# A change to a kernel

A Trainium2 kernel in raw Bass. Each change is traced through the code before it is run; then its result is given, and at the end why.

## The inputs

From the reference program:

~~~python
D_MODEL = 1024
BATCH = 1
SEQ = 512
DEPTH = 2
N_HEADS = 4
HEAD_DIM = D_MODEL // N_HEADS
BLOCK = 128
D_FF = 2816
N_EXPERTS = 8
TOP_K = 2
D_FF_EXPERT = D_FF // 4
PLE_DIM = 256
N_A = DEPTH // 2
N_B = DEPTH - N_A
N_DENSE = (DEPTH + 1) // 2
N_MOE = DEPTH // 2
DEEPNORM_ALPHA = (2.0 * DEPTH) ** 0.25
DEEPNORM_BETA = (8.0 * DEPTH) ** -0.25
FORGET_BIAS_INIT = 2.0
LN_EPS = 1e-5
kernel_name = "yoco_stickbreak_fox_moe_deepnorm"
_drawn_inputs = setup_inputs
def setup_inputs(seed: int = 0) -> dict:
    key = jax.random.key(seed)
    ks = jax.random.split(key, 20)
    d = D_MODEL
    f32 = jnp.float32
    sd = d ** -0.5
    beta = DEEPNORM_BETA
    nrm = lambda k, shape: jax.random.normal(k, shape, f32)
    x = nrm(ks[0], (BATCH, SEQ, d))
    p = nrm(ks[1], (DEPTH, BATCH, SEQ, PLE_DIM))
    qkv_col_scale = jnp.concatenate([jnp.ones((2 * d,), f32), jnp.full((d,), beta, f32)])
    a_w_qkv = nrm(ks[2], (N_A, d, 3 * d)) * sd * qkv_col_scale
    a_w_o = nrm(ks[3], (N_A, d, d)) * sd * beta
    kvf_col_scale = jnp.concatenate([jnp.ones((d,), f32), jnp.full((d,), beta, f32),
                                     jnp.ones((N_HEADS,), f32)])
    kvf_w = nrm(ks[4], (d, 2 * d + N_HEADS)) * sd * kvf_col_scale
    kvf_b_f = FORGET_BIAS_INIT + 0.1 * nrm(ks[5], (N_HEADS,))
    b_w_q = nrm(ks[6], (N_B, d, d)) * sd
    b_w_o = nrm(ks[7], (N_B, d, d)) * sd * beta
    ffn_w_gu = nrm(ks[8], (N_DENSE, d, 2 * D_FF)) * sd
    ffn_w_down = nrm(ks[9], (N_DENSE, D_FF, d)) * (D_FF ** -0.5) * beta
    moe_w_router = nrm(ks[10], (N_MOE, d, N_EXPERTS)) * sd
    moe_w_gu = nrm(ks[11], (N_MOE, N_EXPERTS, d, 2 * D_FF_EXPERT)) * sd
    moe_w_down = nrm(ks[12], (N_MOE, N_EXPERTS, D_FF_EXPERT, d)) * (D_FF_EXPERT ** -0.5) * beta
    ple_w_proj = nrm(ks[13], (DEPTH, PLE_DIM, d)) * (PLE_DIM ** -0.5) * beta
    ple_w_gate = nrm(ks[14], (DEPTH, d, d)) * sd
    ln_g = 1.0 + 0.02 * nrm(ks[15], (DEPTH, 2, d))
    ln_b = 0.02 * nrm(ks[16], (DEPTH, 2, d))
    return {"x": x, "p": p, "a_w_qkv": a_w_qkv, "a_w_o": a_w_o,
            "kvf_w": kvf_w, "kvf_b_f": kvf_b_f, "b_w_q": b_w_q, "b_w_o": b_w_o,
            "ffn_w_gu": ffn_w_gu, "ffn_w_down": ffn_w_down,
            "moe_w_router": moe_w_router, "moe_w_gu": moe_w_gu, "moe_w_down": moe_w_down,
            "ple_w_proj": ple_w_proj, "ple_w_gate": ple_w_gate,
            "ln_g": ln_g, "ln_b": ln_b}
def setup_inputs(seed=0):
    import zlib
    import numpy as np
    out = dict(_drawn_inputs(seed))
    spreads = {}
    factors = {'kvf_b_f': 64.0}
    for name, (base, spread) in spreads.items():
        noise = np.random.default_rng([zlib.crc32(name.encode()), seed]).standard_normal(out[name].shape)
        drawn = base * np.exp(spread * noise) if base else spread * noise
        out[name] = jnp.asarray(drawn.astype(out[name].dtype))
    for name, factor in factors.items():
        out[name] = (out[name] * factor).astype(out[name].dtype)
    return out
~~~

## The kernel

This version passes the check below. Parts that the changes do not touch are left out, as marked.

~~~python
from contextlib import ExitStack
import concourse.bass as bass
from concourse import mybir
F32 = mybir.dt.float32
R32 = mybir.dt.float32r
U32 = mybir.dt.uint32
I32 = mybir.dt.int32
ACT = mybir.ActivationFunctionType
ALU = mybir.AluOpType
AX = mybir.AxisListType
P = 128
SEQ = 512
D = 1024
KD = D // P
TT = SEQ // P
# ... lines 16 to 19 left out
KF = FF // P
NE = 8
FE = 704
FW = 512
FR = FE - FW
KE = -(-FE // P)
FE_LAST = FE - (KE - 1) * P
PD = 256
KP = PD // P
# ... lines 29 to 34 left out
RAW = 4
SPLIT = 2
DEEP = 4
CH = 1536
WID = [SEQ - n * P for n in range(TT)]
OFF = [sum(WID[:n]) for n in range(TT)]
TRI = sum(WID)
PHASES = [
# ... lines 43 to 49 stand in the diff
for _n, (_name, _count, _size) in enumerate(PHASES):
    BASE[_name], SIZE[_name], COUNT[_name] = _at, _size, _count
    NEXT_SIZE[_name] = PHASES[_n + 1][2] if _n + 1 < len(PHASES) else 0
    _at += _count
CHUNKS = _at
assert all(b % RAW == 0 for b in BASE.values())
# ... lines 56 to 69 left out
    return nc.Fori(0, NE, engines=[eng.engine], hint_back_edge=True, head_slot={eng.engine: 0})
L0 = BASE["moe"]
SLOTS = 6
def slot_loads(e, c):
    return (L0 // RAW if c % SLOTS < RAW else 0) + 12 // SLOTS * e + c // SLOTS + 1
# ... lines 75 to 85 stand in the diff
def hidden_tiles(half):
    return slice(0, FW // P) if half == 0 else slice(FW // P, KE)
def out_bank(half, t, n):
    return half * (2 if n <= 2 else 4) + t
def share(t, n):
    return 1 if t < n - 1 else TT - n + 1
DRAINED, _n = {}, 0
for _name in ("q0", "k0", "v0", "o0", "gu", "down", "proj0", "gate0", "q1", "k1", "v1", "o1", "proj1", "turn", "gate1"):
    DRAINED[_name] = _n
    _n += 0 if _name in ("proj0", "proj1", "v0", "v1") else COUNT.get(_name, KD)
OUT_HI, _n = {}, 0
for _name in ("q0", "k0", "gu", "q1", "k1"):
    OUT_HI[_name] = _n
    _n += COUNT[_name]
EARLY = ("q0", "o0", "gu", "gate0", "q1", "o1")
# ... lines 101 to 125 left out
def build(nc, x, p, a_w_qkv, a_w_o, kvf_w, kvf_b_f, b_w_q, b_w_o, ffn_w_gu, ffn_w_down,
          moe_w_router, moe_w_gu, moe_w_down, ple_w_proj, ple_w_gate, ln_g, ln_b, out):
    with ExitStack() as ctx:
# ... lines 129 to 139 left out
        def sem(name):
            return ctx.enter_context(nc.semaphore(name))
        x_exact = sb("x_exact", [P, KD, SEQ])
        work0 = place[0]
        x_hi = sb("x_hi", [P, KD, SEQ], R32)
# ... lines 145 to 148 left out
        ring = raw + [at(f"ring{i}", [P, CH], F32, base + 6 * i * 1024) for i in range(SLOTS - RAW)]
# ... lines 150 to 198 left out
        G = (place[0] + 63) // 64 * 64
        KB = 1024
# ... lines 201 to 217 left out
        he = at("he", [P, TT, KE * P], F32, G + 16 * KB)
# ... lines 219 to 269 left out
        WB = [(m + 1) * P for m in range(TT)]
        OB = [sum(WB[:m]) for m in range(TT)]
        bank = [ctx.enter_context(nc.psum_tensor(f"bank{i}", [P, 512], F32)) for i in range(8)]
        x_dram = nc.dram_tensor("x_dram", (SEQ, D), F32, kind="Internal").ap()
        y_dram = nc.dram_tensor("y_dram", (2 * SEQ + P, D), F32, kind="Internal").ap()
        raw_loaded = [sem(f"raw_loaded{i}") for i in range(SLOTS)]
# ... lines 276 to 283 left out
        chunk_done = sem("chunk_done")
# ... lines 285 to 358 left out
        list_step = sem("list_step")
        list_ready = sem("list_ready")
        indexed = sem("indexed")
        padded = sem("padded")
        packed_moved = sem("packed_moved")
# ... lines 364 to 370 stand in the diff
        xg_hi_ready = sem("xg_hi_ready")
        xg_ready = sem("xg_ready")
        silu_ready = sem("silu_ready")
        he_ready = sem("he_ready")
        he_turned = sem("he_turned")
        het_hi_ready = sem("het_hi_ready")
        het_ready = sem("het_ready")
# ... lines 378 to 405 left out
        def flat(slot, k, n):
            return ring[slot][:, 0:k * n].rearrange("p (k n) -> p k n", k=k)
# ... lines 408 to 411 left out
        def _(sp_eng):
            def slot_free(q, j):
                sp_eng.wait_ge(lo_ready, 4 * q + j - RAW + 1)
            def from_cols(w, col0, k=KD, n=P):
                def step(q, i, j, last):
                    if not isinstance(q, int) or q > 0:
                        slot_free(q, j)
                    sp_eng.dma_start(flat(j, k, n), cols(w, col0 + (RAW * i + j) * n, n)).then_inc(raw_loaded[j], 16)
# ... lines 420 to 429 left out
            def v_step(w, col0):
                wv = w.rearrange("(g k p) n -> g p k n", p=P, g=2)
                def step(q, i, j, last):
                    slot_free(q, j)
                    sp_eng.dma_start(flat(j, 4, 256), wv[j % 2][:, :, bass.ds(col0 + (2 * i + j // 2) * 256, 256)]
                                     ).then_inc(raw_loaded[j], 16)
                return step
            def gu_step(q, i, j, last):
                slot_free(q, j)
                sp_eng.dma_start(flat(j, KD, P), cols(ffn_w_gu[0], (2 * i + j // 2) * P + (j % 2) * FF)
                                 ).then_inc(raw_loaded[j], 16)
            def down_step(q, i, j, last):
                wd = ffn_w_down[0].rearrange("(g k p) n -> g p k n", p=P, g=2)
                slot_free(q, j)
                sp_eng.dma_start(flat(j, KF // 2, P), wd[j % 2][:, :, bass.ds((2 * i + j // 2) * P, P)]
                                 ).then_inc(raw_loaded[j], 16)
# ... lines 446 to 467 left out
            quads(sp_eng, "proj0", from_cols(ple_w_proj[0], 4 * P, KP, P))
# ... lines 469 to 474 left out
            quads(sp_eng, "proj1", from_cols(ple_w_proj[1], 0, KP, 256))
            q0 = BASE["moe"] // RAW
            def raw_free(e, c):
                if c < RAW:
                    sp_eng.wait_ge(lo_ready, L0 - RAW + c + 1)
                elif c < SLOTS:
                    sp_eng.wait_ge(rows_copied, TT)
# ... lines 482 to 503 stand in the diff
                    src = moe_w_down[0][bass.ds(e, 1), r0:r0 + full * P, col:col + 512]
                    s = (8 + c) % SLOTS
                    sp_eng.dma_start(flat(s, 3, 512)[:, 0:full, :], src.rearrange("e (k p) n -> p (e k) n", p=P)
                                     ).then_inc(raw_loaded[s], 16)
                    if c >= 2:
                        src = moe_w_down[0][bass.ds(e, 1), (KE - 1) * P:FE, col:col + 512]
                        sp_eng.dma_start(ring[s][0:FE_LAST, 1024:1536], src.rearrange("e p n -> (e p) n")
                                         ).then_inc(last_loaded[c - 2], 16)
            def load_gate(c):
                if c < SLOTS:
                    raw_free(NE, c)
                else:
                    sp_eng.wait_ge(lo_ready, low_count(NE, c - RAW))
                s = c if c < SLOTS else c - RAW
                rows = ple_w_gate[1][2 * P * (c % RAW):2 * P * (c % RAW + 1), c // RAW * 512:(c // RAW + 1) * 512]
                sp_eng.dma_start(flat(s, 2, 512), rows.rearrange("(k p) n -> p k n", p=P)).then_inc(raw_loaded[s], 16)
# ... lines 520 to 544 left out
        def _(pool):
# ... lines 546 to 557 left out
            for t, op, fill, mult, step in cuts:
                pool.affine_select(out=t[:, :], in_=t[:, :], pattern=[[step, P]], compare_op=op, fill=fill,
                                   base=0, channel_multiplier=mult).then_inc(built, 1)
# ... lines 561 to 577 left out
            def gather_rows(rows, count_e):
                def body(n):
                    for t in range(n):
# ... lines 581 to 583 left out
                        ).then_inc(xg_loaded, 16 * share(t, n))
                by_tiles(pool, count_e, body)
            def gather(e, indexed_to):
                pool.tensor_copy(gather_i[:, :], token_i[:, bass.ds(TT * e, TT)]).then_inc(indexed, 1)
                pool.wait_ge(indexed, indexed_to)
                gather_rows(gather_i, pool.value_load(tiles_i[0:1, bass.ds(e, 1)], min_val=1, max_val=TT))
            def store_rows(e, indexed_to):
                def add_halves(n):
                    if n == 2:
                        y = y_tok[1][0:HALF, :].rearrange("p (k n) -> p k n", n=2 * P)
                        pool.tensor_tensor(y, y, y_rest, ALU.add).then_inc(y_added, 1)
                    else:
                        pool.nop().then_inc(y_added, 1)
                def store(n):
                    for t in range(n):
                        r = HALF if packed(t, n) else P
                        pool.indirect_dma_start(y_dram, bass.IndirectOffsetOnAxis(ap=store_i[0:r, t:t + 1], axis=0),
                                                y_tok[t][0:r, :], None).then_inc(y_stored, 16 * share(t, n))
# ... lines 602 to 624 left out
        def _(pe):
# ... lines 626 to 633 left out
            def expert_weights(e, c):
                pe.wait_ge(lo_ready, low_count(e, c))
# ... lines 636 to 679 left out
            def value_chunk(l, c):
# ... lines 681 to 683 left out
                for t in range(TT):
                    for k in range(4):
                        w, kk = slice(k * 256, (k + 1) * 256), c % 2 * 4 + k
# ... lines 687 to 753 left out
            tiles("q0", x_hi, x_lo, arriving=0, between={3: turn_ln})
            tiles("k0", x_hi, x_lo, ahead=1)
# ... lines 756 to 811 left out
            def down_step(q, i, j, last):
# ... lines 813 to 815 left out
                for k in range(KF // 2):
                    w, kk = slice(k * P, (k + 1) * P), j % 2 * (KF // 2) + k
# ... lines 818 to 938 left out
            def turn_first(e):
                pe.wait_ge(xg_loaded, 16 * TT * e + 16 * TT)
                turn_tile(0).then_inc(first_turned, 1)
            def turn_x(e, count_e):
                def body(n):
                    pe.wait_ge(first_turned, e + 1)
                    pe.nop().then_inc(xg_turned, share(0, n))
                    for t in range(1, n):
                        if t >= 2:
                            pe.wait_ge(xg_ready, TT * e + t - 1)
                        turn_tile(t).then_inc(xg_turned, share(t, n))
                by_tiles(pe, count_e, body)
            q0 = BASE["moe"] // RAW
# ... lines 952 to 971 stand in the diff
                    kk = c // 2 * 3 + k
                    o, m_hi, m_lo = bank[out_bank(c % 2, t, n)][:, :], w_hi[c][:, k * 512:(k + 1) * 512], w_lo[c][:, k * 512:(k + 1) * 512]
                    if packed(t, n):
                        mm = packed_mm(o, het_hi[:, kk, P:2 * P], m_hi, m_lo, kk == 0, kk == KE - 1)
                    else:
                        mm = mm3(o, het_hi[:, kk, t * P:(t + 1) * P], het_lo[:, kk, t * P:(t + 1) * P], m_hi, m_lo,
                                 kk == 0, kk == KE - 1)
                return mm
            def turn_hidden(e, half, n):
# ... lines 981 to 1023 stand in the diff
                        if c == 1:
                            pe.wait_ge(xg_ready, TT * e + 2 * TT)
                        for t in range(n):
                            mm = second_half(t, c, n)
                        mm.then_inc(chunk_done, 1)
                by_tiles(pe, here, body)
            pe.wait_ge(list_ready, 1)
            def turn_all(n):
                for t in range(n):
# ... lines 1033 to 1037 left out
                    if t == 0:
                        mm.then_inc(first_turned, 1)
                        pe.wait_ge(first_turned, 1)
                        pe.nop().then_inc(xg_turned, share(0, n))
                    else:
                        mm.then_inc(xg_turned, share(t, n))
# ... lines 1044 to 1076 left out
        def _(act):
            def split_hi(q, j, n, last64=None):
                act.wait_ge(raw_loaded[j], 16 * (q + 1))
                if not isinstance(q, int) or 4 * q + j >= SPLIT:
                    act.wait_ge(chunk_done, 4 * q + j - 1)
                if last64 is None:
                    act.copy(w_hi[j % 2][:, 0:n], raw[j][:, 0:n]).then_inc(hi_ready, 1)
                else:
                    act.wait_ge(last_loaded[j // 2], last64)
                    act.copy(w_hi[j % 2][:, 0:1024], raw[j][:, 0:1024])
                    act.copy(w_hi[j % 2][0:FE_LAST, 1024:1536], raw[j][0:FE_LAST, 1024:1536]).then_inc(hi_ready, 1)
# ... lines 1088 to 1093 left out
            def deep_ahead(q, i, j):
                if 4 * i + j + DEEP - 1 < COUNT["gate1"]:
                    c = 4 * q + j + DEEP - 1
                    act.wait_ge(raw_loaded[c % RAW], 16 * (c // RAW + 1))
                    act.wait_ge(chunk_done, c + 1 - DEEP)
                    act.copy(w_hi[c % DEEP][:, 0:SIZE["gate1"]], raw[c % RAW][:, 0:SIZE["gate1"]]).then_inc(hi_ready, 1)
            def tiles_hi(name, dst, scale=1.0, between={}):
                def step(q, i, j, last):
                    ahead(name, q, j, last)
                    act.wait_ge(chunk_done, 4 * q + j + 1)
# ... lines 1104 to 1110 left out
            def value_hi(l, g):
                for b in range(2):
                    if b:
                        act.wait_ge(chunk_done, BASE[VALUES[l]] + 2 * g + 2)
# ... lines 1115 to 1118 left out
            def embed_hi(name, j):
                s, c = embed_place(name, j)
                act.wait_ge(raw_loaded[j], 16 * (BASE[name] // RAW + 1))
# ... lines 1122 to 1221 left out
            tiles_hi("q0", q_hi, SCALE)
            tiles_hi("k0", k_hi)
# ... lines 1224 to 1259 left out
            def gu_step(q, i, j, last):
# ... lines 1261 to 1268 left out
                act.wait_ge(chunk_done, 4 * q + j + 1)
                act.activation(h_tmp[j // 2][:, :], bank[j - 1][:, :], ACT.Silu).then_inc(gated, 1)
                act.wait_ge(hidden, m + 1)
                act.copy(h_hi[:, m, :], h_tmp[j // 2][:, :]).then_inc(out_hi, 2)
# ... lines 1273 to 1290 left out
            def turned_b(h, m):
                act.wait_ge(w_turned, TT * h + m + 1)
                src = bank[m][:, 0:WB[m]].rearrange("p (n t) -> p n t", t=P)
                act.copy(wt[:, 0:m + 1, DT * h, m * P:(m + 1) * P], src).then_inc(wt_hi_ready, 1)
# ... lines 1295 to 1311 left out
            def rows_out(j):
                act.wait_ge(chunk_done, BASE["proj1"] + j + 1)
# ... lines 1314 to 1319 left out
            for t in range(TT):
                act.wait_ge(rows_turned, t + 1)
                act.copy(x_rows[:, t, 0:512], bank[ROW_BANKS[t]][:, :])
                act.copy(x_rows[:, t, 512:1024], bank[ROW_BANKS[t] + 1][:, :]).then_inc(rows_copied, 1)
# ... lines 1324 to 1334 left out
            q0 = BASE["moe"] // RAW
# ... lines 1336 to 1338 left out
            def x_high(e, count_e):
                def body(n):
                    for t in range(n):
# ... lines 1342 to 1345 left out
                        w = HALF if packed(t, n) else P
                        for b in range(2):
                            op = act.copy(x_hi[:, 4 * b:4 * b + 4, t * P:t * P + w],
                                          bank[6 - t % 2 * 2 + b][:, :].rearrange("p (k t) -> p k t", t=P)[:, :, 0:w])
                        op.then_inc(xg_hi_ready, share(t, n))
                by_tiles(act, count_e, body)
            def deep_hi(e, c):
                e, c = (e, c) if c < 12 else (e + 1, c - 12)
                j, s = c % DEEP, ring[c % SLOTS]
                act.wait_ge(raw_loaded[c % SLOTS], 16 * slot_loads(e, c))
# ... lines 1356 to 1403 stand in the diff
                    for c in range(2, 4):
                        deep_hi(e, 8 + c + DEEP - 1)
                        act.wait_ge(chunk_done, 4 * q0 + 12 * e + 8 + c + 1)
                        if c == 2:
                            act.wait_ge(y_free, e + 1)
                        for t in range(n):
                            f, b = slice(c % 2 * 512, (c % 2 + 1) * 512), bank[out_bank(c % 2, t, n)]
                            if packed(t, n):
                                act.copy(y_tok[1][0:HALF, f], b[0:HALF, :])
                                act.copy(y_rest[:, c % 2 * 2:c % 2 * 2 + 2, :], b[HALF:P, :].rearrange("p (k n) -> p k n", n=2 * P)
                                         ).then_inc(banks_out, share(t, n))
                            else:
                                act.copy(y_tok[t][:, f], b[:, :]).then_inc(banks_out, share(t, n))
                    if n > 2:
                        act.wait_ge(y_free, e + 2)
                        act.copy(settled[:, :], eps[:, :])
                by_tiles(act, count_e, body)
            act.wait_ge(rows_stored, 16 * TT)
            act.wait_ge(chunk_done, 4 * q0)
            deep_hi(0, 1)
            act.activation(x_back[0][:, :], x_rows[:, 0, :], ACT.Copy, scale=ALPHA).then_inc(x_scaled, 1)
            x_high(0, count(0))
# ... lines 1426 to 1437 stand in the diff
                act.wait_ge(raw_loaded[s], 16 * ((L0 // RAW if s < RAW else 0) + 12 // SLOTS * NE + (1 if c < SLOTS else 2)))
                if c == RAW - 1:
                    act.wait_ge(chunk_done, BASE["gate1"])
                else:
                    act.wait_ge(xg_ready, TT * NE + TT)
                act.copy(gate_hi[c][:, 0:n], ring[s][:, 0:n]).then_inc(hi_ready, 1)
# ... lines 1444 to 1487 left out
        def _(dve):
            def minus(dst, a, b):
                return dve.tensor_tensor(dst, a, b, ALU.subtract)
            def split_lo(q, j, n, last64=False):
                dve.wait_ge(hi_ready, 4 * q + j + 1)
                if last64:
                    minus(w_lo[j % 2][:, 0:1024], raw[j][:, 0:1024], w_hi[j % 2][:, 0:1024].bitcast(F32))
                    minus(w_lo[j % 2][0:FE_LAST, 1024:1536], raw[j][0:FE_LAST, 1024:1536],
                          w_hi[j % 2][0:FE_LAST, 1024:1536].bitcast(F32)).then_inc(lo_ready, 1)
# ... lines 1497 to 1654 left out
            tiles_lo("q0", q_hi, q_lo, SCALE, between={3: copy_ln})
            mask(floor_a)
            tiles_lo("k0", k_hi, k_lo)
# ... lines 1658 to 1758 left out
            def turned_b(h, m):
                dve.wait_ge(wt_hi_ready, TT * h + m + 1)
                src = bank[m][:, 0:WB[m]].rearrange("p (n t) -> p n t", t=P)
# ... lines 1762 to 1805 left out
            dve.tensor_tensor(sel_any[:, 0:TT, :], sel[:, 0, :, :], sel[:, 1, :, :], ALU.add).then_inc(route_step, 1)
# ... lines 1807 to 1813 left out
            dve.tensor_scalar(tiles_f[0][:, 0:NE], counts, float(P), 1.0, ALU.is_gt, ALU.add).then_inc(slot_step, 1)
# ... lines 1815 to 1817 left out
            dve.scalar_tensor_tensor(out=tiles_f[1][:, 0:NE], in0=counts, scalar=1.5 * P, in1=tiles_f[0][:, 0:NE],
                                     op0=ALU.is_gt, op1=ALU.add).then_inc(slot_step, 1)
# ... lines 1820 to 1822 left out
            dve.scalar_tensor_tensor(out=tiles_f[0][:, 0:NE], in0=counts, scalar=3.0 * P, in1=tiles_f[1][:, 0:NE],
                                     op0=ALU.is_gt, op1=ALU.add).then_inc(slot_step, 1)
# ... lines 1825 to 1835 left out
            dve.scalar_tensor_tensor(out=place_d[:, :, :], in0=place_f[:, :, :], scalar=-2.0 * SEQ, in1=part_f[0][:, :, :],
                                     op0=ALU.add, op1=ALU.subtract).then_inc(split_step, 1)
# ... lines 1838 to 1845 left out
            def read_list():
                dve.wait_ge(list_done, 1)
                dve.tensor_scalar(place_c[:, :], bank[6][:, 0:SLOT_TILES], spare[:, 0:1], None, ALU.add).then_inc(list_step, 1)
# ... lines 1849 to 1854 left out
                dve.tensor_tensor(past[0][:, :], past[0][:, :], past[1][:, :], ALU.add).then_inc(list_step, 1)
                dve.wait_ge(list_step, 3)
                dve.tensor_tensor(token_i[:, :], past[0][:, :], place_c[:, :], ALU.add).then_inc(list_ready, 1)
            read_list()
            ahead("proj1", q_proj, 2, False)
            dve.wait_ge(gate_exp, 1)
            dve.tensor_scalar(g_sum[:, :], g_exp[:, :], 1.0, None, ALU.add).then_inc(gate_step, 1)
            dve.wait_ge(gate_step, 1)
            dve.reciprocal(g_one[:, :], g_sum[:, :]).then_inc(gate_step, 1)
            dve.wait_ge(gate_step, 2)
            dve.tensor_tensor(g_two[:, :], g_exp[:, :], g_one[:, :], ALU.mult).then_inc(gate_step, 1)
            ahead("proj1", q_proj, 3, True)
            q0 = BASE["moe"] // RAW
            for t in range(TT):
# ... lines 1869 to 1875 stand in the diff
                def body(n):
                    for t in range(n):
                        dve.wait_ge(xg_hi_ready, TT * e + t + 1)
                        for b in range(2):
                            k, s = slice(4 * b, 4 * b + 4), slice(t * P, (t + 1) * P)
                            src = bank[6 - t % 2 * 2 + b][:, :].rearrange("p (k t) -> p k t", t=P)
                            if packed(t, n):
                                op = low(x_hi[:, k, P + HALF:2 * P], src[:, :, 0:HALF], x_hi[:, k, P:P + HALF])
                            else:
                                op = low(x_lo[:, k, s], src, x_hi[:, k, s])
                        op.then_inc(xg_ready, share(t, n))
                by_tiles(dve, count_e, body)
            def deep_lo(e, c):
                e, c = (e, c) if c < 12 else (e + 1, c - 12)
                j, s = c % DEEP, ring[c % SLOTS]
                dve.wait_ge(hi_ready, L0 + 12 * e + c + 1)
                n = chunk_size(c)
                minus(w_lo[j][:, 0:n], s[:, 0:n], w_hi[j][:, 0:n].bitcast(F32)).then_inc(lo_ready, 1)
            def turned_lo_parts(e, half, n):
# ... lines 1895 to 1901 stand in the diff
                        op = low(het_hi[:, k, P + HALF:2 * P], src[:, :, 0:HALF], het_hi[:, k, P:P + HALF])
                    else:
                        op = low(het_lo[:, k, s], src, het_hi[:, k, s])
# ... lines 1905 to 1946 stand in the diff
            deep_lo(0, 2)
            with experts(nc, dve) as e:
# ... lines 1949 to 1955 stand in the diff
                dve.wait_ge(hi_ready, BASE["gate1"] + c + 1)
                if c >= RAW:
                    dve.wait_ge(lo_ready, low_count(NE, c - RAW))
                minus(gate_lo[c][:, 0:n], ring[c if c < SLOTS else c - RAW][:, 0:n], gate_hi[c][:, 0:n].bitcast(F32)).then_inc(lo_ready, 1)
            def combine(t):
                dve.wait_ge(y_first_loaded[t], 16)
                dve.wait_ge(x_scaled, t + 1)
                dve.scalar_tensor_tensor(out=y_one[:, t, :], in0=y_one[:, t, :], scalar=g_one[:, t:t + 1],
                                         in1=x_back[t][:, :], op0=ALU.mult, op1=ALU.add).then_inc(first_added, 1)
                dve.wait_ge(first_added, t + 1)
                dve.wait_ge(y_loaded[t], 16)
                dve.scalar_tensor_tensor(out=y_two[:, t, :], in0=y_two[:, t, :], scalar=g_two[:, t:t + 1],
                                         in1=y_one[:, t, :], op0=ALU.mult, op1=ALU.add, accum_out=row_stats[:, 0, t:t + 1]
# ... lines 1969 to 1972 left out
            def gain(t):
                dve.wait_ge(centre_ready, t + 1)
                dve.scalar_tensor_tensor(out=y_one[:, t, :], in0=y_two[:, t, :], scalar=row_stats[:, 1, t:t + 1],
                                         in1=g_row[:, :], op0=ALU.add, op1=ALU.mult).then_inc(gained, 1)
            def finish_norm(t):
# ... lines 1978 to 1981 left out
                for h in range(2):
                    f = slice(h * 512, (h + 1) * 512)
                    dve.scalar_tensor_tensor(out=y_two[:, t, f], in0=y_one[:, t, f], scalar=row_stats[:, 4, t:t + 1],
                                             in1=b_row[:, f], op0=ALU.mult, op1=ALU.add).then_inc(x3_ready, 1)
# ... lines 1986 to 1990 left out
            def output(t):
                for h in range(2):
                    f = slice(h * 512, (h + 1) * 512)
                    dve.wait_ge(sig_ready, 2 * t + h + 1)
                    dve.tensor_tensor(y_one[:, t, f], x_back[t][:, f], proj_tok[:, t, f], ALU.mult).then_inc(gate_scaled, 1)
                    dve.wait_ge(gate_scaled, 2 * t + h + 1)
                    dve.tensor_tensor(y_one[:, t, f], y_one[:, t, f], y_two[:, t, f], ALU.add).then_inc(out_ready, 1)
# ... lines 1998 to 2038 left out
~~~

## The check

Each version is built for the chip and then run in the instruction-level simulator with its race detector on. The run must end, and the outputs must be finite and agree with the reference within bounds. A version can fail by a data race, a semaphore race, a deadlock, NaN or inf, wrong values, a read of memory that it has not written, or a refusal by the build. The simulator fills memory that was never written with NaN and refuses most reads of bytes that still belong to an earlier tile.

## Change 1, to the kernel above

~~~diff
--- before.py
+++ after.py
@@ -43,7 +43,7 @@
     ("q0", 8, KD * P), ("k0", 8, KD * P), ("v0", 8, 4 * 256), ("o0", 8, KD * P),
     ("ple0", 4, KP * P), ("gu", 2 * KF, KD * P), ("down", 16, KF // 2 * P), ("proj0", 4, KP * P), ("gate0", 8, KD * P),
     ("q1", 8, KD * P), ("k1", 8, KD * P), ("v1", 8, 4 * 256), ("o1", 8, KD * P),
-    ("proj1", 4, KP * 256), ("moe", NE * 12, CH), ("gate1", 8, KD * P),
+    ("proj1", 4, KP * 256), ("moe", NE * 12, 2 * FE), ("gate1", 8, KD * P),
 ]
 BASE, SIZE, COUNT, NEXT_SIZE = {}, {}, {}, {}
 _at = 0
@@ -75,11 +75,13 @@
 def low_count(e, c):
     return L0 + 12 * e + c + 1
 def chunk_size(c):
-    return (1536, 1536, 1024, 1536, 1536, 1024)[c] if c < 6 else 1536
-def rest_bank(t, n):
-    return 2 + t if n <= 2 else t
-def hidden_bank(half, t, n):
-    return 6 + t if half == 0 and n <= 2 else 4 + t
+    return 2 * FE if c < 8 else 1536
+def up_bank(t, n):
+    return 4 + t if n <= 2 else t
+def rest_bank(u, t, n):
+    return (6 if u else 2) + t if n <= 2 else 4 + t
+def hidden_bank(half, t):
+    return 4 * half + t
 HALF = P // 2
 def packed(t, n):
     return n == 2 and t == 1
@@ -364,7 +366,7 @@
         packed_sum = sem("packed_sum")
         y_added = sem("y_added")
         y_summed = sem("y_summed")
-        rest_loaded = [sem(f"rest_loaded{i}") for i in range(2)]
+        up_done = sem("up_done")
         xg_loaded = sem("xg_loaded")
         first_turned = sem("first_turned")
         xg_turned = sem("xg_turned")
@@ -482,22 +484,14 @@
                 e, c = (e, c - SLOTS) if c >= SLOTS else (e - 1, c + 12 - SLOTS)
                 sp_eng.wait_ge(lo_ready, low_count(e, c))
             with experts(nc, sp_eng) as e:
-                for c in range(6):
-                    k0, nk, col = c % 3 * 3, (3, 3, 2)[c % 3], c // 3 * FE
+                for c in range(8):
+                    k0, col = c % 4 * 2, c // 4 * FE
                     if c == 3:
                         sp_eng.wait_ge(xg_loaded, 16 * TT)
-                    src = moe_w_gu[0][bass.ds(e, 1), k0 * P:(k0 + nk) * P, col:col + FW]
+                    src = moe_w_gu[0][bass.ds(e, 1), k0 * P:(k0 + 2) * P, col:col + FE]
                     raw_free(e, c)
-                    sp_eng.dma_start(flat(c, nk, FW), src.rearrange("e (k p) n -> p (e k) n", p=P)
-                                     ).then_inc(raw_loaded[c], 16)
-                for c in (6, 7):
-                    s, raw_at = c % SLOTS, flat(c % SLOTS, 4, 2 * FR)
-                    src = moe_w_gu[0][bass.ds(e, 1), (c - 6) * 4 * P:(c - 5) * 4 * P, :]
-                    raw_free(e, c)
-                    sp_eng.dma_start(raw_at[:, :, 0:FR], src[:, :, FW:FE].rearrange("e (k p) n -> p (e k) n", p=P)
-                                     ).then_inc(raw_loaded[s], 16)
-                    sp_eng.dma_start(raw_at[:, :, FR:2 * FR], src[:, :, FE + FW:2 * FE].rearrange("e (k p) n -> p (e k) n", p=P)
-                                     ).then_inc(rest_loaded[s], 16)
+                    sp_eng.dma_start(flat(c % SLOTS, 2, FE), src.rearrange("e (k p) n -> p (e k) n", p=P)
+                                     ).then_inc(raw_loaded[c % SLOTS], 16)
                 for c in range(4):
                     full, r0, col = (3, 2)[c // 2], c // 2 * 3 * P, c % 2 * 512
                     raw_free(e, 8 + c)
@@ -952,20 +946,24 @@
             def packed_mm(o, s_both, m_hi, m_lo, start, stop):
                 pe.matmul(o, s_both, m_hi, start=start, stop=False, skip_group_check=True)
                 return pe.matmul(o, s_both, m_lo, start=False, stop=stop, skip_group_check=True)
-            def x_columns(o, t, n, kk, c, w):
+            def x_columns(o, t, n, kk, c, w, start):
                 m_hi, m_lo = w_hi[c % DEEP][:, w], w_lo[c % DEEP][:, w]
                 if packed(t, n):
-                    return packed_mm(o, x_hi[:, kk, P:2 * P], m_hi, m_lo, kk == 0, kk == KD - 1)
+                    return packed_mm(o, x_hi[:, kk, P:2 * P], m_hi, m_lo, start, kk == KD - 1)
                 return mm3(o, x_hi[:, kk, t * P:(t + 1) * P], x_lo[:, kk, t * P:(t + 1) * P], m_hi, m_lo,
-                           kk == 0, kk == KD - 1)
-            def wide_columns(t, c, n):
-                for k in range((3, 3, 2)[c % 3]):
-                    mm = x_columns(bank[c // 3 * 4 + t][:, :], t, n, c % 3 * 3 + k, c, slice(k * FW, (k + 1) * FW))
+                           start, kk == KD - 1)
+            def wide_columns(c, n):
+                for t in range(n):
+                    for k in range(2):
+                        kk, b = c % 4 * 2 + k, t if c < 4 else up_bank(t, n)
+                        mm = x_columns(bank[b][:, :], t, n, kk, c, slice(k * FE, k * FE + FW), kk == 0)
                 return mm
-            def rest_columns(t, c, n):
-                for k in range(4):
-                    mm = x_columns(bank[rest_bank(t, n)][:, 0:2 * FR], t, n, (c - 6) * 4 + k, c,
-                                   slice(k * 2 * FR, (k + 1) * 2 * FR))
+            def rest_columns(c, n):
+                for t in range(n):
+                    for k in range(2):
+                        kk, u = c % 4 * 2 + k, c // 4
+                        mm = x_columns(bank[rest_bank(u, t, n)][:, 0:FR], t, n, kk, c,
+                                       slice(k * FE + FW, (k + 1) * FE), kk == 0)
                 return mm
             def second_half(t, c, n):
                 for k in range(3):
@@ -981,43 +979,46 @@
                 for t in range(n):
                     pe.wait_ge(he_ready, 8 * e + half * TT + t + 1)
                     for i, k in enumerate(range(KE)[hidden_tiles(half)]):
-                        mm = pe.transpose(bank[hidden_bank(half, t, n)][:, i * P:(i + 1) * P],
+                        mm = pe.transpose(bank[hidden_bank(half, t)][:, i * P:(i + 1) * P],
                                           he[:, t, k * P:(k + 1) * P], ident[:, :])
                     mm.then_inc(he_turned, share(t, n))
             def expert(e):
                 here, after = count(e), count(e + 1)
                 def body(n):
-                    for c in range(8):
+                    for c in range(6):
                         expert_weights(e, c)
                         if c == 0:
                             pe.wait_ge(xg_ready, TT * e + TT)
                             pe.wait_ge(banks_out, 8 * e + (4 if n <= 2 else 8))
-                        if c == 3:
+                        if c == 4 and n > 2:
+                            pe.wait_ge(silu_ready, 8 * e + 2 * TT)
+                        wide_columns(c, n)
+                        if c == 0:
                             pe.wait_ge(banks_out, 8 * e + 8)
-                        if c == 6 and n > 2:
-                            pe.wait_ge(silu_ready, 8 * e + TT)
-                        for t in range(n):
-                            mm = wide_columns(t, c, n) if c < 6 else rest_columns(t, c, n)
-                        mm.then_inc(chunk_done, 1)
-                        if c == 6:
-                            turn_hidden(e, 0, n)
+                        rest_columns(c, n).then_inc(chunk_done, 1)
+                    expert_weights(e, 6)
+                    wide_columns(6, n)
+                    expert_weights(e, 7)
+                    wide_columns(7, n).then_inc(up_done, 1)
+                    rest_columns(6, n).then_inc(chunk_done, 1)
+                    rest_columns(7, n).then_inc(chunk_done, 1)
+                    turn_hidden(e, 0, n)
+                    turn_hidden(e, 1, n)
+                    if n <= 2:
+                        turn_first(e + 1)
                     expert_weights(e, 8)
                     pe.wait_ge(het_ready, 8 * e + TT)
-                    if n > 2:
-                        pe.wait_ge(he_ready, 8 * e + 2 * TT)
                     for t in range(n):
                         mm = second_half(t, 0, n)
                     mm.then_inc(chunk_done, 1)
-                    turn_hidden(e, 1, n)
                     if n <= 2:
                         expert_weights(e, 9)
                         for t in range(n):
                             mm = second_half(t, 1, n)
                         mm.then_inc(chunk_done, 1)
+                    pe.wait_ge(het_ready, 8 * e + 2 * TT)
                     if n > 2:
-                        pe.wait_ge(het_ready, 8 * e + 2 * TT)
-                    turn_first(e + 1)
-                    pe.wait_ge(het_ready, 8 * e + 2 * TT)
+                        turn_first(e + 1)
                     turn_x(e + 1, after)
                     for c in range(2 if n <= 2 else 1, 4):
                         expert_weights(e, 8 + c)
@@ -1356,48 +1357,42 @@
                 act.wait_ge(chunk_done, L0 + 12 * e + c + 1 - DEEP)
                 if c in (10, 11):
                     act.wait_ge(last_loaded[c - 10], 16 * e + 16)
-                if c in (6, 7):
-                    act.wait_ge(rest_loaded[c - 6], 16 * e + 16)
                 n = chunk_size(c)
                 act.copy(w_hi[j][:, 0:n], s[:, 0:n]).then_inc(hi_ready, 1)
             def hidden_hi(e, half, n):
                 for t in range(n):
                     act.wait_ge(he_turned, 8 * e + half * TT + t + 1)
                     ks, w = hidden_tiles(half), HALF if packed(t, n) else P
-                    src = bank[hidden_bank(half, t, n)][:, 0:len(range(KE)[ks]) * P].rearrange("p (k t) -> p k t", t=P)
+                    src = bank[hidden_bank(half, t)][:, 0:len(range(KE)[ks]) * P].rearrange("p (k t) -> p k t", t=P)
                     act.copy(het_hi[:, ks, t * P:t * P + w], src[:, :, 0:w]).then_inc(het_hi_ready, share(t, n))
             def until_turned(e, count_e):
                 def body(n):
-                    for c in range(10):
+                    for c in range(7):
                         deep_hi(e, c + DEEP - 1)
-                        if c == 2:
-                            act.wait_ge(chunk_done, 4 * q0 + 12 * e + 3)
+                        if c == 3:
+                            act.wait_ge(chunk_done, 4 * q0 + 12 * e + 4)
                             if n == 2:
-                                act.copy(he[0:HALF, 2, 0:FW], bank[1][HALF:P, :]).then_inc(packed_moved, 1)
+                                act.copy(he[0:HALF, 2, 0:FW], bank[1][HALF:P, :])
+                                act.copy(he[0:HALF, 2, FW:FE], bank[3][HALF:P, 0:FR]).then_inc(packed_moved, 1)
                             else:
                                 act.nop().then_inc(packed_moved, 3)
-                            for t in range(n):
-                                if packed(t, n):
-                                    act.wait_ge(packed_sum, 3 * e + 1)
-                                    act.activation(he[0:HALF, 1, 0:FW], he[0:HALF, 1, 0:FW], ACT.Silu).then_inc(silu_ready, share(t, n))
-                                else:
-                                    act.activation(he[:, t, 0:FW], bank[t][:, :], ACT.Silu).then_inc(silu_ready, share(t, n))
-                        if c == 5 and n == 2:
-                            act.wait_ge(chunk_done, 4 * q0 + 12 * e + 6)
-                            act.copy(he[0:HALF, 3, 0:FW], bank[5][HALF:P, :]).then_inc(packed_moved, 1)
-                        if c == 7:
-                            act.wait_ge(chunk_done, 4 * q0 + 12 * e + 8)
-                            if n == 2:
-                                act.copy(he[0:HALF, 2, 0:2 * FR], bank[3][HALF:P, 0:2 * FR]).then_inc(packed_moved, 1)
-                            for t in range(n):
-                                if packed(t, n):
-                                    act.wait_ge(packed_sum, 3 * e + 3)
-                                    act.activation(he[0:HALF, 1, FW:FE], he[0:HALF, 2, 0:FR], ACT.Silu).then_inc(silu_ready, share(t, n))
-                                else:
-                                    act.activation(he[:, t, FW:FE], bank[rest_bank(t, n)][:, 0:FR], ACT.Silu
-                                                   ).then_inc(silu_ready, share(t, n))
-                        if c in (6, 8):
-                            hidden_hi(e, c // 8, n)
+                            for half, f in enumerate((slice(0, FW), slice(FW, FE))):
+                                for t in range(n):
+                                    if packed(t, n):
+                                        act.wait_ge(packed_sum, 3 * e + 1)
+                                        act.activation(he[0:HALF, 1, f], he[0:HALF, 1, f], ACT.Silu).then_inc(silu_ready, share(t, n))
+                                    elif half == 0:
+                                        act.activation(he[:, t, f], bank[t][:, :], ACT.Silu).then_inc(silu_ready, share(t, n))
+                                    else:
+                                        act.activation(he[:, t, f], bank[rest_bank(0, t, n)][:, 0:FR], ACT.Silu).then_inc(silu_ready, share(t, n))
+                    if n == 2:
+                        act.wait_ge(up_done, e + 1)
+                        act.copy(he[0:HALF, 3, 0:FW], bank[5][HALF:P, :]).then_inc(packed_moved, 1)
+                        act.wait_ge(chunk_done, 4 * q0 + 12 * e + 8)
+                        act.copy(he[0:HALF, 3, FW:FE], bank[7][HALF:P, 0:FR]).then_inc(packed_moved, 1)
+                    hidden_hi(e, 0, n)
+                    hidden_hi(e, 1, n)
+                    deep_hi(e, 10)
                 by_tiles(act, count_e, body)
             def second_product(e, count_e):
                 def body(n):
@@ -1426,12 +1421,14 @@
             act.wait_ge(x_scaled, 1)
             deep_hi(0, 2)
             act.nop().then_inc(banks_out, 8)
-            act.wait_ge(padded, 1)
+            act.wait_ge(padded, 2)
             act.preload_act_table_set("silu_and_others")
             with experts(nc, act) as e:
                 here, after = count(e), count(e + 1)
                 until_turned(e, here)
                 x_high(e + 1, after)
+                deep_hi(e, 11)
+                deep_hi(e, 12)
                 second_product(e, here)
             def gate_high(c):
                 s, n = c if c < SLOTS else c - RAW, SIZE["gate1"]
@@ -1869,7 +1866,8 @@
                 dve.memset(he[:, t, FE:], 0.0)
             dve.memset(he[HALF:P, 1, 0:FE], 0.0)
             dve.wait_ge(rows_copied, TT)
-            dve.memset(ring[5][FE_LAST:, chunk_size(5):], 0.0).then_inc(padded, 1)
+            for s in (4, 5):
+                dve.memset(ring[s][FE_LAST:, 2 * FE:], 0.0).then_inc(padded, 1)
             def count(e):
                 return dve.value_load(tiles_i[0:1, bass.ds(e, 1)], min_val=1, max_val=TT)
             def x_low(e, count_e):
@@ -1895,7 +1893,7 @@
                 for t in range(n):
                     k, s = hidden_tiles(half), slice(t * P, (t + 1) * P)
                     dve.wait_ge(het_hi_ready, 8 * e + half * TT + t + 1)
-                    src = bank[hidden_bank(half, t, n)][:, 0:len(range(KE)[k]) * P].rearrange("p (k t) -> p k t", t=P)
+                    src = bank[hidden_bank(half, t)][:, 0:len(range(KE)[k]) * P].rearrange("p (k t) -> p k t", t=P)
                     if n > 2 and half == t == 0:
                         dve.wait_ge(y_free, e + 1)
                     if packed(t, n):
@@ -1905,42 +1903,35 @@
                     op.then_inc(het_ready, share(t, n))
             def until_turned(e, count_e):
                 def body(n):
-                    for c in range(9):
+                    for c in range(7):
                         deep_lo(e, c + DEEP - 1)
-                        if c == 2:
+                        if c == 3:
                             if n == 2:
                                 dve.wait_ge(packed_moved, 3 * e + 1)
-                                dve.tensor_tensor(he[0:HALF, 1, 0:FW], he[0:HALF, 2, 0:FW], bank[1][0:HALF, :], ALU.add
+                                dve.tensor_tensor(he[0:HALF, 1, 0:FW], he[0:HALF, 2, 0:FW], bank[1][0:HALF, :], ALU.add)
+                                dve.tensor_tensor(he[0:HALF, 1, FW:FE], he[0:HALF, 2, FW:FE], bank[3][0:HALF, 0:FR], ALU.add
                                                   ).then_inc(packed_sum, 1)
                             else:
                                 dve.nop().then_inc(packed_sum, 3)
-                        if c == 5:
-                            dve.wait_ge(chunk_done, 4 * q0 + 12 * e + 6)
-                            for t in range(n):
-                                if packed(t, n):
-                                    o, up = he[0:HALF, 1, 0:FW], he[0:HALF, 3, 0:FW]
-                                    dve.wait_ge(packed_moved, 3 * e + 2)
-                                    dve.tensor_tensor(up, up, bank[5][0:HALF, :], ALU.add).then_inc(packed_sum, 1)
-                                    dve.wait_ge(packed_sum, 3 * e + 2)
-                                else:
-                                    o, up = he[:, t, 0:FW], bank[4 + t][:, :]
-                                dve.wait_ge(silu_ready, 8 * e + t + 1)
-                                dve.tensor_tensor(o, o, up, ALU.mult).then_inc(he_ready, share(t, n))
-                        if c == 7:
+                    for half, f in enumerate((slice(0, FW), slice(FW, FE))):
+                        if half == 0:
+                            dve.wait_ge(up_done, e + 1)
+                        else:
                             dve.wait_ge(chunk_done, 4 * q0 + 12 * e + 8)
-                            if n == 2:
-                                both = he[0:HALF, 2, 0:2 * FR]
-                                dve.wait_ge(packed_moved, 3 * e + 3)
-                                dve.tensor_tensor(both, both, bank[3][0:HALF, 0:2 * FR], ALU.add).then_inc(packed_sum, 1)
-                            for t in range(n):
-                                if packed(t, n):
-                                    o, up = he[0:HALF, 1, FW:FE], he[0:HALF, 2, FR:2 * FR]
-                                else:
-                                    o, up = he[:, t, FW:FE], bank[rest_bank(t, n)][:, FR:2 * FR]
-                                dve.wait_ge(silu_ready, 8 * e + TT + t + 1)
-                                dve.tensor_tensor(o, o, up, ALU.mult).then_inc(he_ready, share(t, n))
-                        if c in (6, 8):
-                            turned_lo_parts(e, c // 8, n)
+                        for t in range(n):
+                            up = bank[up_bank(t, n)][:, :] if half == 0 else bank[rest_bank(1, t, n)][:, 0:FR]
+                            o = he[:, t, f]
+                            if packed(t, n):
+                                o, moved = he[0:HALF, 1, f], he[0:HALF, 3, f]
+                                dve.wait_ge(packed_moved, 3 * e + 2 + half)
+                                dve.tensor_tensor(moved, moved, up[0:HALF, :], ALU.add).then_inc(packed_sum, 1)
+                                dve.wait_ge(packed_sum, 3 * e + 2 + half)
+                                up = moved
+                            dve.wait_ge(silu_ready, 8 * e + half * TT + t + 1)
+                            dve.tensor_tensor(o, o, up, ALU.mult).then_inc(he_ready, share(t, n))
+                    turned_lo_parts(e, 0, n)
+                    turned_lo_parts(e, 1, n)
+                    deep_lo(e, 10)
                 by_tiles(dve, count_e, body)
             deep_lo(0, 1)
             x_low(0, count(0))
@@ -1949,7 +1940,7 @@
                 here, after = count(e), count(e + 1)
                 until_turned(e, here)
                 x_low(e + 1, after)
-                for c in (12, 13, 14):
+                for c in (11, 12, 13, 14):
                     deep_lo(e, c)
             def gate_low(c):
                 n = SIZE["gate1"]
~~~

### Trace

1. Hunks in order.
- PHASES: "moe" size CH (1536) becomes 2*FE (1408); touches SIZE["moe"] and NEXT_SIZE["proj1"].
- Helpers: `chunk_size` is 1408 for c<8; new `up_bank`, `rest_bank(u,t,n)`, `hidden_bank(half,t)=4*half+t`.
- Semaphores: `rest_loaded` goes, `up_done` comes.
- SP: eight gate/up chunks of 2×704 columns into `ring[c % 6]`, `raw_loaded`.
- PE helpers: `start` argument, `wide_columns`, `rest_columns`, banks 0–7.
- PE `expert`: new order; waits on `banks_out`, `silu_ready`, `he_ready`, `het_ready`; increments `up_done`.
- ACT: `rest_loaded` wait removed; Silu at c==3; `deep_hi` 10, 11, 12 moved; `padded` 2.
- DVE: memsets of `ring[4]`, `ring[5]` from column 1408; `until_turned` rewritten; `deep_lo` 11 moved after `x_low`.

2. Counts per expert. `chunk_done`: 6+2+4 = 12. `raw_loaded`: chunks c and c+6 share a slot, two loads each, matching `12 // SLOTS * e`. `deep_hi` covers 3..9, 10, 11, 12, then 13, 14 in `second_product`; `deep_lo` covers 3..9, 10, 11..14; both in order. `packed_moved` and `packed_sum` each total 3. `silu_ready`, `he_ready`, `he_turned`: `share` sums to 4 per half, 8 in all. `padded` reaches 2. All constants agree.

3. Chunk 0 of expert 0 is split by `ahead("proj1", q_proj, 3, True)` with NEXT_SIZE = 1408, the exact width SP loads. With L0 = 148 (0 mod 4), `chunk_done ≥ L0+c+1-DEEP` frees `w_hi[c%4]`. Chunk 6's increment now rides on `rest_columns(6)`, its last reader. The Trainium skill, "TensorE: Matmul & The Clock Gate", states that matmuls start and end in program order, so that increment covers the buffer.

4. Padding. `deep_hi` of chunks 10 and 11 copies 1536 columns of slots 4 and 5 on all partitions. The down DMAs fill 0:1024 fully and 1024:1536 on partitions 0:64. Chunks 4 and 5 fill 0:1408 on all partitions; the memset fills 64:128 × 1408:1536. Every byte has a writer, and the memset is disjoint from all expert DMAs. ACT waits `padded ≥ 2`; DVE reads behind `hi_ready`. The start partition 64 is a quadrant edge. Closed by `act.wait_ge(padded, 2)`.

5. Banks for n ≤ 2: gate wide 0,1; gate rest 2,3; up wide 4,5; up rest 6,7; out half 0 in 0,1, half 1 in 2,3. At c=0, `banks_out ≥ 8e+4` frees 0,1 and `≥ 8e+8` precedes the rest write into 2,3. Up banks at c=4: 4,5 held the hidden half 1 of e−1, freed by `het_ready, 8*e + 2*TT` of that trip; 4–7 held turned x, freed by `xg_ready ≥ 4e+4`. Each group has its own bank with `kk == 0` as start.

6. Does `turn_hidden(e,0)` overwrite a gate bank still being read? Bank t is written after `he_ready ≥ 8e+t+1`, which follows `silu_ready ≥ 8e+t+1` of that tile. For packed t=1 the Silu waits `packed_sum ≥ 3e+1`, raised by the second DVE add, after the bank[1] add in DVE's FIFO. `turn_hidden(e,1)` writes bank 4+t after the half-1 `he_ready`, later in DVE order than every read of 4,5. For n>2 it follows the multiply that read bank 4+t itself.

7. `turn_first(e+1)` for n ≤ 2. The body of `turn_tile` is left out; `x_high` reads tile 0 from banks 6,7. It now follows `turn_hidden(e,1)`, whose last wait is `he_ready ≥ 8e+5` (n=1) or `8e+6` (n=2). Bank 6 is read by the t=0 multiply, bank 7 by the ACT copy (before `packed_moved 3e+3`) and the DVE add (before `packed_sum 3e+3`); both precede that last increment. For n=2 values run 1, 4, 5, 8, so a wait for 6 is met only at 8. `x_high(e+1)` overwrites `x_hi` only after `first_turned` (tile 0) or `xg_turned` (later tiles), behind all x matmuls. `turn_x` tile 1 writes 4,5 after `het_ready 8e+8`.

8. Banks for n>2: gate wide 0..3, gate rest 4..7, up wide again 0..3, up rest again 4..7. The c=4 wait `silu_ready ≥ 8e+8` frees all eight. Is it reachable? ACT runs `deep_hi(e,6)` (needs `chunk_done +3`), waits `+4`, then the Silus; PE gives +4 after c=3. `lo_ready` for chunk 4 came from `deep_lo(4)` earlier. The raw slot for chunk 6 needs only `low_count(e,0)`. No cycle. `second_half(t,0)` writes bank t after `het_ready ≥ 8e+4`; `second_half(t,1)` into 4+t waits `xg_ready, TT*e + 2*TT`.

9. Deadlock at chunks 6/7. PE needs `lo_ready` 7 before any +7. `deep_hi(7)` needs `chunk_done +4`; `deep_hi(8)` +5; `deep_hi(9)` +6, all given inside the c<6 loop. `deep_hi(10)` needs +7, given before the turns. ACT then runs `hidden_hi` 0,1, `deep_hi(10)`, `x_high(e+1)`. For n>2 PE runs `second_half` 0 (+9, chunk 8 low ready), waits `het_ready +8`, turns x; tiles t≥2 need `xg_ready` from `x_low`, reached after `deep_lo(10)`. `deep_hi(11)` needs +8, `deep_hi(12)` +9, `deep_hi(13)` +10, which comes from c=1 after `xg_ready`. The chain advances. At e=7, `deep_hi(12..14)` are gate1 chunks 0..2 copied at 1408 columns from slots holding 1024 new and older written columns. The gather side (`xg_loaded`, `y_free`) is left out.

10. Engine pairs on one bank, n=2. `act.copy(he[0:HALF,3,0:FW], bank[5][HALF:P])` follows `up_done`; the DVE read of bank 5 follows `packed_moved 3e+2`. Meanwhile PE writes 6,7 and, behind `he_ready ≥ 8e+1`, bank 0. ACT reads bank 7 after +8 while DVE reads bank 6 or 5; PE turns into 0,1, then bank 4. The ACT Silu of bank 0 runs beside DVE adds on banks 1 and 3: distinct banks; that of bank 2 follows `packed_sum ≥ 3e+1`. For n>2, DVE reads bank t after `up_done` while PE writes 4..7; `hidden_hi(0)` reads bank t after `he_turned` while DVE reads t+1 or 4+t. `turned_lo_parts` follows `het_hi_ready` per bank.

11. `he` hazards. Silu of e writes `he[:,t,FW:FE]` earlier than before; the transposes of e−1 precede `chunk_done +4` in PE order. `he[0:64,2]` and `he[0:64,3]` as scratch: DVE reads of e−1 precede `he_ready`, hence PE progress, hence the ACT waits. The transpose of `he[:,t,0:512]` may overlap a DVE write of `he[:,t,512:704]`: disjoint bytes. The DVE multiply reads `moved` after its own `packed_sum` wait. The packed half-1 Silu reads `he[0:64,1,FW:FE]` after `packed_sum 3e+1`, raised by its writer. Half-1 transposes read columns 512:768; 704:768 come from the memset, rows 64:128 of tile 1 from the memset or earlier experts.

12. Semaphore ambiguity. `up_done` has one incrementer. The `act.nop()` and `dve.nop()` bumps of 3 fall at c==3; earlier waiters on lower values belong to previous experts, and increments of e−1 precede them through the `chunk_done` chain. `raw_loaded[s]` second load is gated by `raw_free` on `lo_ready`, after ACT's wait on the first.

13. Values. Chunk c holds rows c%4*256.. and columns c//4*704..; `kk = c%4*2+k` and slices `k*FE..k*FE+FW`, `k*FE+FW..(k+1)*FE` match the flat layout. Gate is u=0, up is u=1. Operands are legal: one PSUM input per DVE op, 192 even columns.

14. No fault was found in the printed lines. The riskiest new access is `turn_first(e+1)` writing banks 6,7 just after they served as up-rest banks; it is closed by the `he_ready` wait in `turn_hidden(e,1,n)`. The forecast is a pass.

Verdict before the run: it passes the check (chance of passing: 77 in 100).

### Result

The version passed the check. It also gave the right result on a Trainium2 chip.

## Why change 1 passed

A near version failed with a data race:

~~~text
PsumBankConflict: PSUM bank conflict (core 0): Activation READ(bank2) and the earlier PE WRITE(bank2) both use PSUM bank 2, partitions 0-31, and nothing orders them: the earlier instruction is PE instruction #4641 and engine Activation is only synchronized with PE instructions through #4622.
Prior Instruction I-4969 :  PE Matmult out=[dt.float32@bank2_set+192:[[512, 128], [1, 192]]] in=[dt.float32r@w_hi1_57_set+512:[[1536, 128], [1, 192]], dt.float32r@x_hi_50_set+1024:[[4096, 128], [1, 128]]] start_tensor_calc=False stop_tensor_calc=False tile_size=(128, 128) tile_position=(0, 0) 
[cut]
~~~

From that version to this one (the hunks that bear on the fault; one other is left out):

~~~diff
--- before.py
+++ after.py
@@ -79,6 +79,6 @@
 def up_bank(t, n):
     return 4 + t if n <= 2 else t
-def rest_bank(t, n):
-    return 2 + t if n <= 2 else 4 + t
+def rest_bank(u, t, n):
+    return (6 if u else 2) + t if n <= 2 else 4 + t
 def hidden_bank(half, t):
     return 4 * half + t
@@ -963,6 +963,6 @@
                     for k in range(2):
                         kk, u = c % 4 * 2 + k, c // 4
-                        mm = x_columns(bank[rest_bank(t, n)][:, u * FR:(u + 1) * FR], t, n, kk, c,
-                                       slice(k * FE + FW, (k + 1) * FE), kk == 0 and u == 0)
+                        mm = x_columns(bank[rest_bank(u, t, n)][:, 0:FR], t, n, kk, c,
+                                       slice(k * FE + FW, (k + 1) * FE), kk == 0)
                 return mm
             def second_half(t, c, n):
@@ -1385,10 +1385,10 @@
                                         act.activation(he[:, t, f], bank[t][:, :], ACT.Silu).then_inc(silu_ready, share(t, n))
                                     else:
-                                        act.activation(he[:, t, f], bank[rest_bank(t, n)][:, 0:FR], ACT.Silu).then_inc(silu_ready, share(t, n))
+                                        act.activation(he[:, t, f], bank[rest_bank(0, t, n)][:, 0:FR], ACT.Silu).then_inc(silu_ready, share(t, n))
                     if n == 2:
                         act.wait_ge(up_done, e + 1)
                         act.copy(he[0:HALF, 3, 0:FW], bank[5][HALF:P, :]).then_inc(packed_moved, 1)
                         act.wait_ge(chunk_done, 4 * q0 + 12 * e + 8)
-                        act.copy(he[0:HALF, 3, FW:FE], bank[3][HALF:P, FR:2 * FR]).then_inc(packed_moved, 1)
+                        act.copy(he[0:HALF, 3, FW:FE], bank[7][HALF:P, 0:FR]).then_inc(packed_moved, 1)
                     hidden_hi(e, 0, n)
                     hidden_hi(e, 1, n)
~~~

The weakest place is the 192-column rest product for n ≤ 2. ACT reads the gate rest in `act.activation(he[:, t, f], bank[rest_bank(0, t, n)][:, 0:FR], ACT.Silu)` after `chunk_done` reaches `4 * q0 + 12 * e + 4`. PE's only wait before chunk 4 on those Silu reads is `if c == 4 and n > 2: pe.wait_ge(silu_ready, ...)`; `expert_weights` waits only for splits that ACT issues before the Silus. So for n ≤ 2 the up-rest matmuls of chunks 4 and 5 can run beside that read.

The near version put them in the same bank, `bank[rest_bank(t, n)][:, u * FR:(u + 1) * FR]`. The message shows this: the PE write goes to `bank2_set+192`, 192 columns wide (u = 1, t = 0), and the ACT read of bank 2, likely the Silu of columns 0:192, is not ordered with it. The rule comes from the Trainium skill, "PSUM — Partial Sum Buffer", and the message agrees: two engines on one bank and quadrant collide even at disjoint columns. The near version's effect on a chip is not run.

The line that keeps this version right is `return (6 if u else 2) + t if n <= 2 else 4 + t`: gate rest in banks 2, 3, up rest in 6, 7. For n > 2 both share bank 4 + t, and the `silu_ready` wait for `8 * e + 2 * TT` orders them.

The trace in hindsight. The forecast was right. Step 5 decided it by listing "gate rest 2,3" and "up rest 6,7" as separate banks for n ≤ 2; step 8 closed the shared banks for n > 2 with the `silu_ready` wait. One number in it is false: step 3 gives L0 = 148, while the counts in `PHASES`, with KF = 2816 / 128 = 22, sum to 144 before "moe". Both are 0 mod 4, so what step 3 concludes stands. The trace did not ask directly whether PE's chunks 4 onward overlap the Silu reads when that wait is skipped, and step 14 ranked `turn_first(e+1)` as the riskiest access, whereas the near version broke at the rest banks. Step 3 rested on the left-out body of `ahead`, step 7 on `turn_tile`, step 9 on the gather side and on the source of chunks 12 to 14 at e = 7; the pass settles these for the inputs run.

To carry over. When a change lets PE start a second product while ACT or DVE still reads the first, check for every tile count that the two use different PSUM banks, or different quadrants of one bank, or that a wait orders them. Disjoint columns of one bank do not separate them.
